# Start-up order of the first weight unit: its load, its high/low split across engines, and an early ScalarE activation

A Trainium2 kernel in raw Bass, reviewed for correctness before it was run.

## The reference

~~~python
import jax, jax.numpy as jnp
from jax import lax
import numpy as np
D_MODEL = 1024
BATCH = 1
SEQ = 512
DEPTH = 1
DEC_BATCH = 1
DEC_SEQ = 32
PAST_LEN = 1024
CHUNK = 64
D_MIX = D_MODEL
D_MLSTM = D_MIX // 2
D_RET = D_MIX - D_MLSTM
H_M = 4
H_R = 4
DH_M = D_MLSTM // H_M
DH_R = D_RET // H_R
D_FF = ((8 * D_MODEL // 3 + 255) // 256) * 256
D_IN = 4 * D_MLSTM + 4 * D_RET + 2 * H_M
ROPE_BASE = 10000.0
EPS = 1e-6
GN_EPS = 1e-5
LOG_GAMMA = np.log(1.0 - 2.0 ** (-5.0 - np.arange(H_R))).astype(np.float32)
kernel_name = "hymba_mlstm_retention_macaron_stream_step"
def rms_norm(x, g):
    xf = x.astype(jnp.float32)
    y = xf * lax.rsqrt(jnp.mean(xf * xf, axis=-1, keepdims=True) + EPS)
    return (y * g.astype(jnp.float32)).astype(x.dtype)
def swiglu(x, wg, wu, wd):
    return (jax.nn.silu(x @ wg) * (x @ wu)) @ wd
def heads(a, n_heads):
    b, s, _ = a.shape
    return a.reshape(b, s, n_heads, -1).transpose(0, 2, 1, 3)
def head_group_norm(h, g):
    mu = jnp.mean(h, axis=-1, keepdims=True)
    var = jnp.mean(jnp.square(h - mu), axis=-1, keepdims=True)
    hn = (h - mu) * lax.rsqrt(var + GN_EPS)
    b, nh, s, d = h.shape
    return hn.transpose(0, 2, 1, 3).reshape(b, s, nh * d) * g.astype(jnp.float32)
def rope(x, pos):
    half = x.shape[-1] // 2
    inv = ROPE_BASE ** (-jnp.arange(half, dtype=jnp.float32) / half)
    ang = pos.astype(jnp.float32)[:, None] * inv[None, :]
    cos, sin = jnp.cos(ang), jnp.sin(ang)
    x1, x2 = x[..., :half], x[..., half:]
    return jnp.concatenate([x1 * cos - x2 * sin, x1 * sin + x2 * cos], axis=-1)
def mlstm_chunk(carry, inp):
    C, n, m = carry
    q, k, v, ig, lf = inp
    L = q.shape[2]
    b = jnp.cumsum(lf, axis=-1)
    causal = jnp.tril(jnp.ones((L, L), dtype=bool))
    logw = jnp.where(causal, b[..., :, None] - b[..., None, :] + ig[..., None, :], -jnp.inf)
    log_prev = b + m[..., None]
    m_t = jnp.maximum(log_prev, jnp.max(logw, axis=-1))
    w = jnp.exp(logw - m_t[..., None])
    a = jnp.exp(log_prev - m_t)
    s = jnp.einsum('bhtd,bhsd->bhts', q, k) * w
    num = a[..., None] * jnp.einsum('bhtd,bhde->bhte', q, C) + jnp.einsum('bhts,bhse->bhte', s, v)
    den = a * jnp.einsum('bhtd,bhd->bht', q, n) + jnp.sum(s, axis=-1)
    h = num / jnp.maximum(jnp.abs(den), jnp.exp(-m_t))[..., None]
    m_last = m_t[..., -1]
    w_last = jnp.exp(b[..., -1:] - b + ig - m_last[..., None])
    a_last = jnp.exp(b[..., -1] + m - m_last)
    C_new = a_last[..., None, None] * C + jnp.einsum('bhs,bhsd,bhse->bhde', w_last, k, v)
    n_new = a_last[..., None] * n + jnp.einsum('bhs,bhsd->bhd', w_last, k)
    return (C_new, n_new, m_last), h
def retention_chunk(R, inp):
    q, k, v = inp
    L = q.shape[2]
    lg = jnp.asarray(LOG_GAMMA)
    idx = jnp.arange(L, dtype=jnp.float32)
    diff = idx[:, None] - idx[None, :]
    decay = jnp.where(diff >= 0, jnp.exp(lg[:, None, None] * jnp.maximum(diff, 0.0)), 0.0)
    scores = jnp.einsum('bhtd,bhsd->bhts', q, k) * decay
    inner = jnp.einsum('bhts,bhse->bhte', scores, v)
    cross = jnp.exp(lg[:, None] * (idx + 1.0))
    out = inner + cross[:, :, None] * jnp.einsum('bhtd,bhde->bhte', q, R)
    tail = jnp.exp(lg[:, None] * (L - 1.0 - idx))
    R_new = jnp.exp(lg * L)[:, None, None] * R + jnp.einsum('hs,bhsd,bhse->bhde', tail, k, v)
    return R_new, out
def chunked_scan(step, state, seqs, L):
    def to_blocks(a):
        bsz, nh, s = a.shape[:3]
        return jnp.moveaxis(a.reshape(bsz, nh, s // L, L, *a.shape[3:]), 2, 0)
    state, out = lax.scan(step, state, tuple(to_blocks(a) for a in seqs))
    out = jnp.moveaxis(out, 0, 2)
    bsz, nh, nc, l, d = out.shape
    return state, out.reshape(bsz, nh, nc * l, d)
def hybrid_mixer(hn, pos, C, n, m, R, w_in, b_gates, g_gn_mlstm, g_gn_ret, w_out):
    f32 = jnp.float32
    S = hn.shape[1]
    L = min(CHUNK, S)
    proj = jnp.einsum('bsd,de->bse', hn, w_in).astype(f32)
    sizes = [D_MLSTM] * 4 + [D_RET] * 4 + [H_M, H_M]
    offs = np.cumsum(sizes)[:-1].tolist()
    mq, mk, mv, mo, rq, rk, rv, rg, i_pre, f_pre = jnp.split(proj, offs, axis=-1)
    bg = b_gates.astype(f32)
    q = heads(mq, H_M)
    k = heads(mk, H_M) * (DH_M ** -0.5)
    v = heads(mv, H_M)
    ig = jnp.transpose(i_pre + bg[:H_M], (0, 2, 1))
    lf = jnp.transpose(jax.nn.log_sigmoid(f_pre + bg[H_M:]), (0, 2, 1))
    (C_new, n_new, m_new), h_m = chunked_scan(mlstm_chunk, (C, n, m), (q, k, v, ig, lf), L)
    y_m = jax.nn.sigmoid(mo) * head_group_norm(h_m, g_gn_mlstm)
    qr = rope(heads(rq, H_R), pos)
    kr = rope(heads(rk, H_R), pos) * (DH_R ** -0.5)
    vr = heads(rv, H_R)
    R_new, h_r = chunked_scan(retention_chunk, R, (qr, kr, vr), L)
    y_r = jax.nn.silu(rg) * head_group_norm(h_r, g_gn_ret)
    y = jnp.concatenate([y_m, y_r], axis=-1).astype(hn.dtype) @ w_out
    return y, (C_new, n_new, m_new, R_new)
def trunk_layer(x, pos, C, n, m, R, g_ffn1, w_ffn1_gate, w_ffn1_up, w_ffn1_down, g_mix, w_in, b_gates,
                g_gn_mlstm, g_gn_ret, w_out, g_ffn2, w_ffn2_gate, w_ffn2_up, w_ffn2_down):
    x = x + 0.5 * swiglu(rms_norm(x, g_ffn1), w_ffn1_gate, w_ffn1_up, w_ffn1_down)
    y, st = hybrid_mixer(rms_norm(x, g_mix), pos, C, n, m, R, w_in, b_gates, g_gn_mlstm, g_gn_ret, w_out)
    x = x + y
    x = x + 0.5 * swiglu(rms_norm(x, g_ffn2), w_ffn2_gate, w_ffn2_up, w_ffn2_down)
    return x, st
def setup_inputs(seed: int = 0) -> dict:
    key = jax.random.key(seed)
    ks = jax.random.split(key, 24)
    nrm = jax.random.normal
    gain = lambda k, d: 1.0 + 0.02 * nrm(k, (DEPTH, d), jnp.float32)
    b_gates = jnp.concatenate([
        0.1 * nrm(ks[10], (DEPTH, H_M), jnp.float32),
        jnp.linspace(3.0, 6.0, H_M, dtype=jnp.float32)[None, :] + 0.1 * nrm(ks[11], (DEPTH, H_M), jnp.float32)], axis=-1)
    return {
        "x_prompt": nrm(ks[0], (BATCH, SEQ, D_MODEL), jnp.float32),
        "x_sample": nrm(ks[1], (DEC_BATCH, DEC_SEQ, D_MODEL), jnp.float32),
        "state_mlstm_C": 0.1 * nrm(ks[2], (DEPTH, DEC_BATCH, H_M, DH_M, DH_M), jnp.float32),
        "state_mlstm_n": 0.1 * nrm(ks[3], (DEPTH, DEC_BATCH, H_M, DH_M), jnp.float32),
        "state_mlstm_m": 0.5 * nrm(ks[4], (DEPTH, DEC_BATCH, H_M), jnp.float32),
        "state_ret_R": 0.1 * nrm(ks[5], (DEPTH, DEC_BATCH, H_R, DH_R, DH_R), jnp.float32),
        "g_ffn1": gain(ks[6], D_MODEL),
        "w_ffn1_gate": nrm(ks[7], (DEPTH, D_MODEL, D_FF), jnp.float32) * D_MODEL ** -0.5,
        "w_ffn1_up": nrm(ks[8], (DEPTH, D_MODEL, D_FF), jnp.float32) * D_MODEL ** -0.5,
        "w_ffn1_down": nrm(ks[9], (DEPTH, D_FF, D_MODEL), jnp.float32) * D_FF ** -0.5,
        "g_mix": gain(ks[12], D_MODEL),
        "w_in": nrm(ks[13], (DEPTH, D_MODEL, D_IN), jnp.float32) * D_MODEL ** -0.5,
        "b_gates": b_gates,
        "g_gn_mlstm": gain(ks[14], D_MLSTM),
        "g_gn_ret": gain(ks[15], D_RET),
        "w_out": nrm(ks[16], (DEPTH, D_MIX, D_MODEL), jnp.float32) * D_MIX ** -0.5,
        "g_ffn2": gain(ks[17], D_MODEL),
        "w_ffn2_gate": nrm(ks[18], (DEPTH, D_MODEL, D_FF), jnp.float32) * D_MODEL ** -0.5,
        "w_ffn2_up": nrm(ks[19], (DEPTH, D_MODEL, D_FF), jnp.float32) * D_MODEL ** -0.5,
        "w_ffn2_down": nrm(ks[20], (DEPTH, D_FF, D_MODEL), jnp.float32) * D_FF ** -0.5,
        "g_final": 1.0 + 0.02 * nrm(ks[21], (D_MODEL,), jnp.float32),
    }
def reference(x_prompt, x_sample, state_mlstm_C, state_mlstm_n, state_mlstm_m, state_ret_R,
              g_ffn1, w_ffn1_gate, w_ffn1_up, w_ffn1_down, g_mix, w_in, b_gates, g_gn_mlstm, g_gn_ret,
              w_out, g_ffn2, w_ffn2_gate, w_ffn2_up, w_ffn2_down, g_final):
    f32 = jnp.float32
    Bp, Sp = x_prompt.shape[0], x_prompt.shape[1]
    pos_p = jnp.arange(Sp)
    pos_s = PAST_LEN + jnp.arange(x_sample.shape[1])
    hp, hs = x_prompt, x_sample
    new_p, new_s = [], []
    for l in range(DEPTH):
        w = (g_ffn1[l], w_ffn1_gate[l], w_ffn1_up[l], w_ffn1_down[l], g_mix[l], w_in[l], b_gates[l],
             g_gn_mlstm[l], g_gn_ret[l], w_out[l], g_ffn2[l], w_ffn2_gate[l], w_ffn2_up[l], w_ffn2_down[l])
        hp, sp = trunk_layer(hp, pos_p,
                             jnp.zeros((Bp, H_M, DH_M, DH_M), f32), jnp.zeros((Bp, H_M, DH_M), f32),
                             jnp.zeros((Bp, H_M), f32), jnp.zeros((Bp, H_R, DH_R, DH_R), f32), *w)
        hs, ss = trunk_layer(hs, pos_s,
                             state_mlstm_C[l].astype(f32), state_mlstm_n[l].astype(f32),
                             state_mlstm_m[l].astype(f32), state_ret_R[l].astype(f32), *w)
        new_p.append(sp)
        new_s.append(ss)
    y_prompt = rms_norm(hp, g_final)
    y_sample = rms_norm(hs, g_final)
    C_p = jnp.stack([s[0] for s in new_p])
    n_p = jnp.stack([s[1] for s in new_p])
    m_p = jnp.stack([s[2] for s in new_p])
    R_p = jnp.stack([s[3] for s in new_p])
    C_s = jnp.stack([s[0] for s in new_s])
    n_s = jnp.stack([s[1] for s in new_s])
    m_s = jnp.stack([s[2] for s in new_s])
    R_s = jnp.stack([s[3] for s in new_s])
    return (y_prompt, y_sample, C_p, n_p, m_p, R_p, C_s, n_s, m_s, R_s)
_drawn_inputs = setup_inputs
def setup_inputs(seed=0):
    import zlib
    import numpy as np
    out = dict(_drawn_inputs(seed))
    spreads = {}
    factors = {'g_ffn1': 3.336, 'g_gn_mlstm': 8.0, 'g_gn_ret': 7.545, 'g_ffn2': 8.0, 'g_final': 2.743}
    for name, (base, spread) in spreads.items():
        noise = np.random.default_rng([zlib.crc32(name.encode()), seed]).standard_normal(out[name].shape)
        drawn = base * np.exp(spread * noise) if base else spread * noise
        out[name] = __import__('jax').numpy.asarray(drawn.astype(out[name].dtype))
    for name, factor in factors.items():
        out[name] = (out[name] * factor).astype(out[name].dtype)
    return out
~~~

## The kernel before

This version passed the check below.

Parts that the change does not touch are left out, as marked.

~~~python
from contextlib import ExitStack
import numpy as np
import concourse.bass as bass
from concourse import mybir
ALU = mybir.AluOpType
ACT = mybir.ActivationFunctionType
F32 = mybir.dt.float32
F32R = mybir.dt.float32r
P = 128
H = 4
EPS = 1e-6
GN_EPS = 1e-5
PAST_LEN = 1024
ROPE_BASE = 10000.0
LOG_GAMMA = np.log(1.0 - 2.0 ** (-5.0 - np.arange(H))).astype(np.float32)
def shape_tables(tp, ts):
    t = tp + ts
    half = P // 2
    inv = (np.float32(ROPE_BASE) ** (-np.arange(half, dtype=np.float32) / half)).astype(np.float32)
    pos = np.concatenate([np.arange(tp), PAST_LEN + np.arange(ts)]).astype(np.float32)
    ang = inv[:, None] * pos[None, :]
    cos = np.cos(ang).astype(np.float32)
# ... lines 23 to 34 left out
def hybrid_trunk_step(nc, x_prompt, x_sample, state_mlstm_C, state_mlstm_n, state_mlstm_m, state_ret_R,
# ... lines 36 to 39 left out
    TP, D = x_prompt.shape[1], x_prompt.shape[2]
    TS = x_sample.shape[1]
    T = TP + TS
    TH = T // 2
    DT = D // P
    F = w_ffn1_gate.shape[2]
    FT = F // P
    NC = TP // P
    CH = [slice(c * P, (c + 1) * P) for c in range(NC)] + [slice(TP, T)]
    V1 = P + 1
    assert D == 8 * P and T % 2 == 0 and TH <= 512 and TP == 512 and TS == 32
    DOWN_K = [(0, 6), (6, 12), (12, 17), (17, FT)]
    U_F1 = 0
    U_D1 = U_F1 + 2 * FT
    U_GATE = U_D1 + 4 * DT
    U_IN = U_GATE + 1
    U_OUT = U_IN + 8 * H
    U_F2 = U_OUT + DT
    U_D2 = U_F2 + 2 * FT
    U_END = U_D2 + 4 * DT
    X_ORDER = (0, 1, NC, 2, 3)
    X_PIECES = [(c, half) for c in X_ORDER for half in ((0, 1) if c < NC else (0,))]
    LAST_CHUNKS = [(0, 1), (2, 3, NC)]
    LAST_COLS = [slice(0, 2 * P), slice(2 * P, T)]
    T_F1 = 0
    T_D1 = T_F1 + 2 * FT
    T_GATE = T_D1 + DT
    T_IN = T_GATE + 1
    T_OUT = T_IN + 8 * H
# ... lines 69 to 82 left out
    with ExitStack() as ctx:
# ... lines 84 to 88 left out
        def sem(name):
            return ctx.enter_context(nc.semaphore(name))
# ... lines 91 to 167 left out
        I_ROW, F_ROW, E_ROW, LF_ROW, M_ROW = range(5)
        B_ROW, BM_ROW = F_ROW, E_ROW
        M_PREV, M_OUT = 4, 9
        ACT_CHUNKS = (NC - 1, NC)
        COS, SIN, DECAY, CROSS = 0, T, 2 * T, 2 * T + H * P
        TAIL, TAIL_S = CROSS + H * P, CROSS + H * P + H
        dense = [ctx.enter_context(nc.psum_tensor(f"dense{n}", [P, 2, 512], F32)) for n in range(2)]
        X = ctx.enter_context(nc.psum_tensor("core_banks", [P, 4, 512], F32))
# ... lines 176 to 258 left out
        act_step = sem("act_step")
        dve_step = sem("dve_step")
        pool_step = sem("pool_step")
        def chained(eng, s):
            count = [0]
            def link(ins):
                count[0] += 1
                ins.then_inc(s, 1)
                eng.wait_ge(s, count[0])
            return link
        def w_rows(w):
            return w[0].rearrange("(k p) n -> p k n", p=P)
        ffns = [(U_F1, T_F1, U_D1, T_D1, w_ffn1_gate, w_ffn1_up, w_ffn1_down),
                (U_F2, T_F2, U_D2, T_D2, w_ffn2_gate, w_ffn2_up, w_ffn2_down)]
        block = ctx.enter_context(nc.Block())
        @block.sync
        def _(sp):
            def load_x(c):
                if c == NC - 1:
                    sp.dma_start(x_tok[:, c, 0:D // 2], x_prompt[0, CH[c], 0:D // 2]).then_inc(x_loaded[c], 16)
                    sp.dma_start(x_tok[:, c, D // 2:D], x_prompt[0, CH[c], D // 2:D]).then_inc(x_end_loaded, 16)
                elif c < NC:
                    sp.dma_start(x_tok[:, c, :], x_prompt[0, CH[c], :]).then_inc(x_loaded[c], 16)
                else:
                    sp.dma_start(x_tok[0:TS, c, :], x_sample[0, :, :]).then_inc(x_loaded[c], 16)
            load_x(0)
            load_x(1)
            sp.dma_start(w_raw[:, 0, :, :], w_rows(w_ffn1_gate)[:, :, 0:P]).then_inc(w_loaded[0], 16)
            load_x(NC)
            load_x(2)
            for n, g in enumerate((g_ffn1, g_mix, g_ffn2)):
                sp.dma_start(gain_rows[n * DT:(n + 1) * DT, :], g[0].rearrange("(k p) -> k p", p=P)).then_inc(gains_loaded, 16)
            sp.dma_start(gain_rows[G_FINAL:G_FINAL + DT, :], g_final.rearrange("(k p) -> k p", p=P)).then_inc(gains_loaded, 16)
            sp.dma_start(gain_rows[G_GN:G_GN + H, :], g_gn_mlstm[0].rearrange("(k p) -> k p", p=P)).then_inc(gains_loaded, 16)
            sp.dma_start(gain_rows[G_GN + H:G_GN + 2 * H, :], g_gn_ret[0].rearrange("(k p) -> k p", p=P)).then_inc(gains_loaded, 16)
            load_x(3)
            sp.dma_start(w_raw[:, 1, :, :], w_rows(w_ffn1_up)[:, :, 0:P]).then_inc(w_loaded[1], 16)
            sp.dma_start(row_small[:, 0:1], b_gates[0, 0:H].rearrange("(h a) -> h a", a=1)).then_inc(gates_loaded, 16)
            sp.dma_start(row_small[:, 1:2], b_gates[0, H:2 * H].rearrange("(h a) -> h a", a=1)).then_inc(gates_loaded, 16)
            sp.dma_start(row_small[:, 2:3], state_mlstm_m[0, 0].rearrange("(h a) -> h a", a=1)).then_inc(gates_loaded, 16)
            def load(i, s, step, source, nk):
                if s >= 2:
                    sp.wait_ge(w_lo_ready, s - 1 + step * i)
                sp.dma_start(w_raw[:, s % 2, 0:nk, :], source).then_inc(w_loaded[s % 2], 16)
            def ffn(u_base, d_base, w_gate, w_up, w_down):
                gate_v, up_v, down_v = w_rows(w_gate), w_rows(w_up), w_rows(w_down)
                if u_base == 0:
                    for u in range(2, 4):
                        load(0, u, 0, (gate_v, up_v)[u % 2][:, :, (u // 2) * P:(u // 2 + 1) * P], DT)
                    sp.dma_start(w_gates[:, :, :], w_rows(w_in)[:, :, 8 * H * P:8 * H * P + 2 * H]).then_inc(gates_loaded, 16)
                with sp.Fori(0 if u_base else 1, FT // 2) as i:
                    for u in range(4):
                        w = (gate_v, up_v)[u % 2]
                        col = i * (2 * P) + (u // 2) * P
                        sp.wait_ge(w_lo_ready, u_base + u - 1 + 4 * i)
                        sp.dma_start(w_raw[:, (u_base + u) % 2, :, :], w[:, :, bass.ds(col, P)])\
                          .then_inc(w_loaded[(u_base + u) % 2], 16)
                with sp.Fori(0, DT) as i:
                    for u, (a, b) in enumerate(DOWN_K):
                        load(i, d_base + u, 4, down_v[:, a:b, bass.ds(i * P, P)], b - a)
            ffn(U_F1, U_D1, w_ffn1_gate, w_ffn1_up, w_ffn1_down)
            in_v = w_rows(w_in)
            for h in range(2 * H):
                for u in range(4):
                    col = (h // H) * 4 * H * P + u * H * P + (h % H) * P
                    load(0, U_IN + 4 * h + u, 0, in_v[:, :, col:col + P], DT)
                if h == 0:
# ... lines 326 to 329 left out
                    for hh in range(H):
                        sp.dma_start(state_in[:, hh, P:V1], state_mlstm_n[0, 0, hh].rearrange("(d a) -> d a", a=1)).then_inc(state_loaded, 16)
            out_v = w_rows(w_out)
            for j in range(DT):
                load(0, U_OUT + j, 0, out_v[:, :, j * P:(j + 1) * P], DT)
# ... lines 335 to 355 left out
        def _(pe):
            def product(s, out, x_hi, x_lo, kts, start, stop, i=0, step=0, slot_k0=0, ready=None):
                for n, kt in enumerate(kts):
                    if ready is not None:
                        ready(kt)
                    k = kt - slot_k0
                    passes = [(w_hi, x_hi), (w_hi, x_lo), (w_lo, x_hi)]
                    for m, (w, x) in enumerate(passes):
                        for half in range(2):
                            last = nc.tensor.matmul(
                                out[:, half, 0:TH], w[:, s % 4, k, :], x(kt)[:, half * TH:(half + 1) * TH],
                                start=start and n == 0 and m == 0, stop=stop and n == len(kts) - 1 and m == 2)
                return last
            SUMS_K = DT // 2 + 1
# ... lines 370 to 386 left out
            def ffn(n, u_base, t_base, d_base, td_base, norm):
                def gate_up(i, s, g):
                    for u in range(4):
                        pe.wait_ge(w_lo_ready, s + u + 1 + 4 * i)
                        t = t_base + s - u_base + u
                        tile_free(t, i, 4)
# ... lines 393 to 403 left out
                def down(i, s, g):
                    for v in range(2):
# ... lines 406 to 409 left out
                        for u, (a, b) in enumerate(DOWN_K):
                            unit = s + 4 * v + u
                            pe.wait_ge(w_lo_ready, unit + 1 + 8 * i)
                            if u == 0:
                                tile_free(t, i, 2)
# ... lines 415 to 428 left out
            def last_tile(s, t):
                for part, cols in enumerate(LAST_COLS):
                    for u, (a, b) in enumerate(DOWN_K):
                        if part == 0:
                            pe.wait_ge(w_lo_ready, s + u + 1)
                            if u == 0:
                                tile_free(t)
# ... lines 436 to 459 left out
            for c, half in X_PIECES:
                if (c, half) == (NC - 1, 0):
                    pe.wait_ge(gains_loaded, 16 * 6)
                    nc.tensor.transpose(X[:, 3, 0:5 * DT], gain_rows[:, :], ident[0:5 * DT, 0:5 * DT]).then_inc(gains_moved, 1)
                pe.wait_ge(x_end_loaded if (c, half) == (NC - 1, 1) else x_loaded[c], 16)
                if c == NC:
                    for j in range(DT):
                        last = nc.tensor.transpose(X[:, 2, j * TS:(j + 1) * TS], x_tok[0:TS, c, j * P:(j + 1) * P],
                                                   ident[0:TS, 0:TS])
                else:
                    if c >= 2:
                        pe.wait_ge(x_taken, X_PIECES.index((c - 2, half)) + 1)
                    for k in range(DT // 2):
                        j = half * DT // 2 + k
# ... lines 474 to 537 left out
            def gate_columns():
# ... lines 539 to 545 left out
                last.then_inc(gate_cols_moved, 1)
            pe.wait_ge(w_lo_ready, U_GATE + 1)
            tile_free(T_GATE)
            product(U_GATE, dense[T_GATE % 2], *xg, range(SUMS_K), True, False, ready=xg_ready(1))
            norm_sums_of(1)
            product(U_GATE, dense[T_GATE % 2], *xg, range(SUMS_K, DT), False, True, ready=xg_ready(1)).then_inc(unit_done, 1)
            for h in range(2 * H):
                for u in range(4):
                    s, t = U_IN + 4 * h + u, T_IN + 4 * h + u
                    pe.wait_ge(w_lo_ready, s + 1)
                    tile_free(t)
                    if h == 0 and u == 2:
# ... lines 558 to 568 left out
            for j, part, step in ((0, range(0, 4), step_updates), (0, range(4, DT - 1), step_mix), (1, range(0, DT - 1), None),
                                  (2, range(0, 2), step_turn), (2, range(2, DT - 1), None)):
                if part[0] == 0:
                    pe.wait_ge(w_lo_ready, U_OUT + j + 1)
                    if j < 2:
                        tile_free(T_OUT + j)
# ... lines 575 to 585 left out
            for j in range(3, DT):
                pe.wait_ge(w_lo_ready, U_OUT + j + 1)
                tile_free(T_OUT + j)
                product(U_OUT + j, out_tile(j), y_hi, y_lo, range(DT), True, True).then_inc(unit_done, 1)
            ffn(1, U_F2, T_F2, U_D2, T_D2, 2)
        @block.scalar
        def _(act):
            link = chained(act, act_step)
            def split_hi(i, s, step):
                if s >= U_END:
                    return
                if s == U_GATE:
                    act.wait_ge(gates_loaded, 16 * 4)
                    act.wait_ge(gate_slots_zeroed, 2)
                    for n in range(2):
                        last = nc.scalar.activation(w_hi[:, s % 4, :, 32 * n:32 * n + H], w_gates[:, :, H * n:H * (n + 1)], ACT.Copy)
                    last.then_inc(w_hi_ready, 1)
                    return
                loads = len([m for m in range(s % 2, s + 1, 2) if m != U_GATE])
                act.wait_ge(w_loaded[s % 2], 16 * loads + 8 * step * i)
                source = w_raw[:, s % 2, 0:k_tiles(s), :]
                if s >= 4:
                    act.wait_ge(unit_done, s - 3 + step * i)
                nc.scalar.activation(w_hi[:, s % 4, 0:k_tiles(s), :], source, ACT.Copy).then_inc(w_hi_ready, 1)
            def square(j, norm):
                act.wait_ge(sq_added, DT * (norm - 1) + j)
                nc.scalar.activation(sq[:, :], xT[:, j, :], ACT.Square).then_inc(sq_ready, 1)
            def normed_hi(i, j, t, g, step):
                if t is not None:
# ... lines 615 to 618 left out
            def root(n):
                act.wait_ge(norm_sums, n + 1)
                nc.scalar.activation(rstd[:, :].rearrange("p (a b) -> p a b", a=2), X[:, 0:2, 0:TH], ACT.Sqrt, scale=1.0 / D,
                                     bias=eps[:, :]).then_inc(norm_root, 1)
            def ffn(n, u_base, t_base, d_base, td_base, norm):
                def gate_up(i, s, g):
# ... lines 625 to 650 left out
                        else:
                            act.wait_ge(evicted, td_base + j + 1 + 2 * i)
                            if j >= 2:
                                act.wait_ge(out_turned, j - 1 + 2 * i)
                            act.wait_ge(gains_ready, 1)
                            nc.scalar.activation(x_gain[:, j % 2, :], xT[:, j + 2 * i, :], ACT.Copy,
                                                 scale=gains[:, bass.ds(G_FINAL + j + 2 * i, 1)]).then_inc(x_gained, 1)
                groups(act, d_base, 4 * DT, 8, down)
            def last_part(part):
                cols, chunks = LAST_COLS[part], LAST_CHUNKS[part]
                act.wait_ge(last_part_taken, part + 1)
                act.wait_ge(out_turned, DT - 2)
                nc.scalar.activation(x_gain[:, (DT - 1) % 2, cols], xT[:, DT - 1, cols], ACT.Copy,
                                     scale=gains[:, G_FINAL + DT - 1:G_FINAL + DT]).then_inc(x_gained, 1)
                act.wait_ge(final_sums, part + 1)
                a = chunks[0]
                last = nc.scalar.activation(rms_tok[:, 0, a:a + 2], X[:, 0, a:a + 2], ACT.Sqrt, scale=1.0 / D, bias=eps[:, :])
                if NC in chunks:
                    last = nc.scalar.activation(rms_tok[0:TS, 0, NC:NC + 1], X[0:TS, 0, NC:NC + 1], ACT.Sqrt, scale=1.0 / D,
                                                bias=eps[0:TS, :])
                last.then_inc(final_root, 1)
                act.wait_ge(final_rstd, part + 1)
                act.wait_ge(out_taken, DT + part)
                c = chunks[1]
                nc.scalar.activation(y_tok[:, c, :], y_tok[:, c, :], ACT.Copy, scale=rms_tok[:, 1, c:c + 1])\
                    .then_inc(y_done[c], 1)
            act.wait_ge(consts_ready, 2)
            for n, c in enumerate(X_ORDER):
                act.wait_ge(x_loaded[c], 16)
                if c == NC - 1:
                    act.wait_ge(x_end_loaded, 16)
                if n:
                    act.wait_ge(x_summed, n)
                r = P if c < NC else TS
                nc.scalar.activation(x_squared[0:r, :], x_tok[0:r, c, :], ACT.Square, accum_out=x_sums[0:r, c:c + 1])\
                    .then_inc(x_summed, 1)
                if c == NC:
                    split_hi(0, 0, 0)
            act.wait_ge(gains_moved, 1)
            nc.scalar.activation(gains[:, :], X[:, 3, 0:5 * DT], ACT.Copy).then_inc(gains_ready, 1)
            for j in range(DT):
                act.wait_ge(x_taken, len(X_PIECES) - (j < DT // 2))
                normed_hi(0, j, None, G_FFN1, 0)
            split_hi(0, 1, 0)
            ffn(0, U_F1, T_F1, U_D1, T_D1, 0)
            def step_values(h):
                act.wait_ge(scores_done, h + 1)
                if h:
                    act.wait_ge(mixed_done, h)
                if h == 0:
                    act.wait_ge(mixer_consts, 1)
                if h == H:
                    act.wait_ge(table_loaded, 16)
                if h >= H:
                    nc.scalar.activation(k_tail[:, 0:NC, :], X[:, 0, :].rearrange("p (c d) -> p c d", c=NC), ACT.Copy,
                                         scale=table[:, TAIL + h - H:TAIL + h - H + 1])
                nc.scalar.activation(v_tok[:, 0:NC, 0:P], X[:, 1, :].rearrange("p (c d) -> p c d", c=NC), ACT.Copy)\
                    .then_inc(v_ready, 1)
            def step_gate(h):
                act.wait_ge(evicted, T_IN + 4 * h + 4)
                if h:
                    act.wait_ge(y_ready, h)
                nc.scalar.activation(gate_act[:, :], proj[:, h % 2, 3, :], ACT.Sigmoid if h < H else ACT.Silu)\
                    .then_inc(gate_act_ready, 1)
# ... lines 715 to 744 left out
            split_hi(0, U_IN + 2, 0)
            link(nc.scalar.activation(unused[:, :], eps[:, :], ACT.Exp))
            act.wait_ge(gates_biased, 1)
            link(nc.scalar.activation(rows[:, E_ROW, :], rows[:, F_ROW, :], ACT.Abs))
            link(nc.scalar.activation(rows[:, LF_ROW, :], rows[:, E_ROW, :], ACT.Exp, scale=-1.0))
            nc.scalar.activation(rows[:, E_ROW, :], rows[:, LF_ROW, :], ACT.Ln, bias=ones[0:H, 0:1]).then_inc(gates_ln, 1)
            link(nc.scalar.activation(unused[:, :], eps[:, :], ACT.Exp))
            for h in range(2 * H):
                for u in range(4):
# ... lines 754 to 788 left out
        def _(dve):
            link = chained(dve, dve_step)
            def split_lo(i, s, step):
                if s >= U_END:
                    return
                dve.wait_ge(w_hi_ready, s + 1 + step * i)
                if s == U_GATE:
                    for n in range(2):
                        last = nc.vector.tensor_tensor(w_lo[:, s % 4, :, 32 * n:32 * n + H], w_gates[:, :, H * n:H * (n + 1)],
                                                       w_hi[:, s % 4, :, 32 * n:32 * n + H].bitcast(F32), ALU.subtract)
                    last.then_inc(w_lo_ready, 1)
                    return
                nk = k_tiles(s)
                nc.vector.tensor_tensor(w_lo[:, s % 4, 0:nk, :], w_raw[:, s % 2, 0:nk, :],
                                        w_hi[:, s % 4, 0:nk, :].bitcast(F32), ALU.subtract).then_inc(w_lo_ready, 1)
            def normed_lo(i, j, norm, g, step):
                dve.wait_ge(xg_hi_ready, DT * norm + j + 1 + step * i)
                nc.vector.scalar_tensor_tensor(
                    xg_lo[:, j + step * i, :], xT[:, j + step * i, :], gains[:, bass.ds(g + j + step * i, 1)],
                    xg_hi[:, j + step * i, :].bitcast(F32), ALU.mult, ALU.subtract).then_inc(xg_lo_ready, 1)
            def invert_root(n):
                dve.wait_ge(norm_root, n + 1)
# ... lines 811 to 818 left out
            def ffn(n, u_base, t_base, d_base, td_base, norm):
                def gate_up(i, s, g):
                    for u in range(4):
                        split_lo(i, s + u + 2, 4)
                        t = t_base + s - u_base + u
                        j = 2 * g + u // 2
# ... lines 825 to 839 left out
                def down(i, s, g):
                    for v in range(2):
                        for u in range(4):
                            split_lo(i, s + 4 * v + u + 2, 8)
                        j = 2 * g + v
                        if n and j == DT - 1:
# ... lines 846 to 872 left out
                dve.wait_ge(out_turned, j + 1 + part)
                a = chunks[0]
                last = nc.vector.tensor_copy(y_tok[:, a:a + 2, j * P:(j + 1) * P],
                                             X[:, 2, a * P:(a + 2) * P].rearrange("p (c d) -> p c d", c=2))
                if NC in chunks:
                    last = nc.vector.tensor_copy(y_tok[0:TS, NC, j * P:(j + 1) * P], X[0:TS, 3, 0:P])
                last.then_inc(out_taken, 1)
                dve.wait_ge(final_root, part + 1)
                last = nc.vector.reciprocal(rms_tok[:, 1, a:a + 2], rms_tok[:, 0, a:a + 2])
                if NC in chunks:
                    last = nc.vector.reciprocal(rms_tok[0:TS, 1, NC:NC + 1], rms_tok[0:TS, 0, NC:NC + 1])
                last.then_inc(final_rstd, 1)
                dve.wait_ge(final_rstd, part + 1)
                dve.wait_ge(out_taken, DT + part)
                for c in (a, NC)[:1 + part]:
                    n = P if c < NC else TS
                    nc.vector.tensor_scalar(y_tok[0:n, c, :], y_tok[0:n, c, :], rms_tok[0:n, 1, c:c + 1], None, ALU.mult)\
                        .then_inc(y_done[c], 1)
            for n, (c, half) in enumerate(X_PIECES):
                dve.wait_ge(x_moved, n + 1)
                if c < NC:
                    tiles = dense[c % 2][:, half, :].rearrange("p (k d) -> p k d", d=P)
                    a = half * DT // 2
                    nc.vector.tensor_copy(xT[:, a:a + DT // 2, CH[c]], tiles).then_inc(x_taken, 1)
                else:
                    tiles = X[:, 2, 0:DT * TS].rearrange("p (k d) -> p k d", d=TS)
                    nc.vector.tensor_copy(xT[:, :, CH[c]], tiles).then_inc(x_taken, 1)
                if (c, half) == (2, 1):
                    split_lo(0, 0, 0)
            for j in range(DT):
                normed_lo(0, j, 0, G_FFN1, 0)
            split_lo(0, 1, 0)
            ffn(0, U_F1, T_F1, U_D1, T_D1, 0)
            def take(t, out, scale=None):
                if scale is None:
                    return nc.vector.tensor_tensor(split_cols(out), halves(dense[t % 2]), split_cols(rstd[:, :]), ALU.mult)
                return nc.vector.scalar_tensor_tensor(split_cols(out), halves(dense[t % 2]), scale, split_cols(rstd[:, :]),
                                                      ALU.mult, ALU.mult)
            def take_rotated(t, n):
                if n:
                    dve.wait_ge(rotated, n)
                else:
                    dve.wait_ge(tables_scaled, 1)
                tile = halves(dense[t % 2])
                nc.vector.tensor_tensor(split_cols(rot[:, 0, :]), tile, split_cols(table[:, COS:COS + T]), ALU.mult)
                for a, b in ((0, 64), (64, 0)):
                    last = nc.vector.tensor_tensor(split_cols(rot[a:a + 64, 1, :]), tile[b:b + 64],
                                                   split_cols(table[b:b + 64, SIN:SIN + T]), ALU.mult)
                last.then_inc(evicted, 1)
            def gate_rows_start():
                dve.wait_ge(unit_done, U_GATE + 1)
                tile = halves(dense[T_GATE % 2])
                nc.vector.tensor_tensor(split_cols(rows[:, I_ROW, :]), tile[0:H], split_cols(rstd[0:H, :]), ALU.mult)
                nc.vector.tensor_tensor(split_cols(rows[:, F_ROW, :]), tile[32:32 + H], split_cols(rstd[32:32 + H, :]), ALU.mult)\
                    .then_inc(evicted, 1)
                dve.wait_ge(evicted, T_GATE + 1)
# ... lines 929 to 934 left out
            def gate_rows_end():
                dve.wait_ge(gates_ln, 1)
                r = lambda n, cols=slice(0, T): rows[:, n, cols]
                link(nc.vector.scalar_tensor_tensor(r(LF_ROW), r(F_ROW), 0.0, r(E_ROW), ALU.min, ALU.subtract))
                nc.vector.tensor_tensor_scan(r(M_ROW, slice(0, TP)), r(LF_ROW, slice(0, TP)), r(I_ROW, slice(0, TP)), 0.0,
                                             ALU.add, ALU.max)
                nc.vector.tensor_tensor_scan(r(M_ROW, CH[NC]), r(LF_ROW, CH[NC]), r(I_ROW, CH[NC]), row_small[:, 2:3],
                                             ALU.add, ALU.max)
                for c in range(NC + 1):
                    n = P if c < NC else TS
                    last = nc.vector.tensor_tensor_scan(r(B_ROW, CH[c]), ones[0:H, 0:n], r(LF_ROW, CH[c]), 0.0, ALU.mult, ALU.add)
                link(last)
                dve.wait_ge(mixer_consts, 1)
                nc.vector.tensor_tensor(r(BM_ROW), r(B_ROW), r(M_ROW), ALU.subtract)
                nc.vector.tensor_tensor(row_cols[0:H, :], r(I_ROW), r(B_ROW), ALU.subtract)
                nc.vector.tensor_scalar(row_cols[32:32 + H, :], r(M_ROW), -1.0, None, ALU.mult)
                nc.vector.tensor_copy(row_small[:, M_PREV + 1:M_PREV + NC], rows[:, M_ROW, P - 1:TP - 1:P])\
# ... lines 952 to 974 left out
            def step_states(h):
# ... lines 976 to 984 left out
                nc.vector.scalar_tensor_tensor(state_s[:, h, :], sample_in, kept(NC, TS), X[:, 1, V1:2 * V1], ALU.mult, ALU.add)
                link(nc.vector.tensor_copy(chain[:, 0, :], add(0)))
                for c in range(1, NC):
                    out = chain[:, c, :] if c < NC - 1 else state_p[:, h, :]
# ... lines 989 to 1048 left out
            for h in range(2 * H):
                for u in range(4):
                    s, t = U_IN + 4 * h + u, T_IN + 4 * h + u
                    split_lo(0, s + 2, 0)
                    dve.wait_ge(unit_done, s + 1)
                    if h >= 2:
# ... lines 1055 to 1071 left out
            step_states(2 * H - 1)
            split_lo(0, U_OUT + 2, 0)
            step_norm(2 * H - 1)
            step_y(2 * H - 1)
            dve.wait_ge(y_hi_ready, 2 * H)
            nc.vector.tensor_tensor(y_lo(2 * H - 1), y_f[:, :], y_hi(2 * H - 1).bitcast(F32), ALU.subtract).then_inc(y_lo_ready, 1)
            split_lo(0, U_OUT + 3, 0)
            for j in range(3):
                add_residual(U_OUT + j, 0, 0, j, out_tile(j), 1.0, 0)
            for j in range(DT):
                if j > 1:
                    split_lo(0, U_OUT + j + 2, 0)
                if j > 2:
                    add_residual(U_OUT + j, 0, 0, j, out_tile(j), 1.0, 0)
                normed_lo(0, j, 2, G_FFN2, 0)
            ffn(1, U_F2, T_F2, U_D2, T_D2, 2)
        @block.gpsimd
        def _(pool):
            link = chained(pool, pool_step)
            def triangle(ap, pattern, op, fill, base=0, mult=1):
                return nc.gpsimd.affine_select(out=ap, in_=ap, compare_op=op, fill=fill, base=base, pattern=pattern,
                                               channel_multiplier=mult)
            link(nc.gpsimd.memset(ident[:, :], 0.0))
            link(triangle(ident[:, :], [[-1, P]], ALU.not_equal, 1.0))
            nc.gpsimd.memset(ones[:, :], 1.0).then_inc(consts_ready, 1)
            nc.gpsimd.memset(eps[:, :], EPS).then_inc(consts_ready, 1)
            def add_square(i, j, norm, step, reset=False):
                if reset:
                    pool.wait_ge(norm_sums, norm)
                    link(nc.gpsimd.memset(sq_sum[:, :], 0.0))
                pool.wait_ge(sq_ready, DT * (norm - 1) + j + 1 + step * i)
                if not reset:
                    pool.wait_ge(sq_added, DT * (norm - 1) + j + step * i)
                nc.gpsimd.tensor_tensor(sq_sum[:, :], sq_sum[:, :], sq[:, :], ALU.add).then_inc(sq_added, 1)
            def ffn(n, u_base, norm):
                def gate_up(i, s, g):
                    for v in range(2):
                        j = 2 * g + v
                        if g == 0 and v == 0:
                            pool.wait_ge(rstd_ready, norm + 1)
                        pool.wait_ge(silu_ready, FT * n + j + 1 + 2 * i)
                        nc.gpsimd.tensor_tensor(gate_r[:, :], gate_s[:, :], rstd[:, :], ALU.mult).then_inc(silu_scaled, 1)
                        pool.wait_ge(h_hi_ready, FT * n + j + 1 + 2 * i)
                        nc.gpsimd.tensor_tensor(h_lo[:, j + 2 * i, :], h_f[:, :], h_hi[:, j + 2 * i, :].bitcast(F32),
                                                ALU.subtract).then_inc(h_lo_ready, 1)
                groups(pool, u_base, 2 * FT, 4, gate_up)
                def down(i, s, g):
                    for v in range(2):
                        if n and 2 * g + v == DT - 1:
                            return
                        add_square(i, 2 * g + v, norm + 1, 2, reset=g == 0 and v == 0)
                        if n == 0 and g == DT // 2 - 1 and v == 0:
                            pool.wait_ge(unit_done, U_GATE - 3)
                            nc.gpsimd.memset(w_hi[:, U_GATE % 4, :, :].bitcast(F32), 0.0).then_inc(gate_slots_zeroed, 1)
                            nc.gpsimd.memset(w_lo[:, U_GATE % 4, :, :].bitcast(F32), 0.0).then_inc(gate_slots_zeroed, 1)
                groups(pool, u_base + 2 * FT, 4 * DT, 8, down)
            link(nc.gpsimd.memset(sq_sum[:, :], 0.0))
            for n, c in enumerate(X_ORDER):
                r = P if c < NC else TS
                pool.wait_ge(x_summed, n + 1)
                nc.gpsimd.tensor_scalar(sq_sum[0:r, CH[c]], ident[0:r, 0:r], x_sums[0:r, c:c + 1], None, ALU.mult)\
                    .then_inc(x_sums_spread, 1)
            ffn(0, U_F1, 0)
            pool.wait_ge(unit_done, U_GATE)
            link(nc.gpsimd.memset(mask[:, :], 0.0))
            link(triangle(mask[:, :], [[1, P]], ALU.is_ge, -1e30, mult=-1))
            link(nc.gpsimd.memset(sel[:, :, :], 1.0))
            link(triangle(sel[:, :, :], [[-1, H], [0, P]], ALU.is_equal, 0.0))
            nc.gpsimd.memset(row_cols[:, :], 0.0)
            nc.gpsimd.memset(neg_m_exp[:, :, :], 1.0)
            nc.gpsimd.memset(v_tok[:, :, P:V1], 1.0)
            nc.gpsimd.memset(small[:, 0, :], 1.0)
            nc.gpsimd.memset(mean_var[:, :, :], 0.0)
            nc.gpsimd.memset(small[:, 6, :], -0.5)
            nc.gpsimd.memset(state_in[:, H:2 * H, P:V1], 0.0).then_inc(mixer_consts, 1)
            def step_q_past(h):
                if h < H:
                    pool.wait_ge(past_ready, h + 1)
                    pool.wait_ge(evicted, T_IN + 4 * h + 1)
                else:
                    pool.wait_ge(rotated, 2 * (h - H) + 1)
                if h:
                    pool.wait_ge(mixed_done, h)
                if h < H:
                    nc.gpsimd.tensor_tensor(q_past[:, :], proj[:, h % 2, 0, :], past[:, :], ALU.mult).then_inc(q_past_ready, 1)
                    return
                grid = lambda ap: ap.rearrange("p (c d) -> p c d", c=NC)
                d = CROSS + (h - H) * P
                cross = table[:, d:d + P].rearrange("p (c d) -> p c d", c=1).broadcast_to([P, NC, P])
                nc.gpsimd.tensor_tensor(grid(q_past[:, 0:TP]), grid(proj[:, h % 2, 0, 0:TP]), cross, ALU.mult)
                nc.gpsimd.tensor_tensor(q_past[:, TP:T], proj[:, h % 2, 0, TP:T], table[:, d:d + TS], ALU.mult)\
                    .then_inc(q_past_ready, 1)
            def step_root(h):
                pool.wait_ge(var_ready, h + 1)
                nc.gpsimd.tensor_tensor(small[:, 3, :], small[:, 2, :], small[:, 6, :], ALU.pow).then_inc(root_ready, 1)
            def step_y_lo(h):
                pool.wait_ge(y_hi_ready, h + 1)
                nc.gpsimd.tensor_tensor(y_lo(h), y_f[:, :], y_hi(h).bitcast(F32), ALU.subtract).then_inc(y_lo_ready, 1)
            for h in range(2 * H):
                for u in range(4):
                    if h >= H and u < 2:
                        pool.wait_ge(evicted, T_IN + 4 * h + u + 1)
                        nc.gpsimd.tensor_tensor(proj[:, h % 2, u, :], rot[:, 0, :], rot[:, 1, :], ALU.add).then_inc(rotated, 1)
                    if h == 1 and u == 3:
                        pool.wait_ge(table_loaded, 16)
                        pool.wait_ge(rstd_ready, 2)
                        nc.gpsimd.tensor_tensor(table[:, COS:COS + T], table[:, COS:COS + T], rstd[:, :], ALU.mult)
                        nc.gpsimd.tensor_tensor(table[:, SIN:SIN + T], table[:, SIN:SIN + T], rstd[:, :], ALU.mult)\
                            .then_inc(tables_scaled, 1)
                    if h and u == 1:
# ... lines 1182 to 1190 left out
_INS = ['x_prompt', 'x_sample', 'state_mlstm_C', 'state_mlstm_n', 'state_mlstm_m', 'state_ret_R', 'g_ffn1',
        'w_ffn1_gate', 'w_ffn1_up', 'w_ffn1_down', 'g_mix', 'w_in', 'b_gates', 'g_gn_mlstm', 'g_gn_ret', 'w_out',
        'g_ffn2', 'w_ffn2_gate', 'w_ffn2_up', 'w_ffn2_down', 'g_final']
def kernel(**inputs):
# ... lines 1195 to 1206 left out
    for name, a in arrays.items():
        args.append(nc.dram_tensor(name, a.shape, _mybir.dt.from_np(a.dtype), kind="ExternalInput").ap())
    for i, shape in enumerate(outs):
        args.append(nc.dram_tensor(f"out_{i}", shape, _mybir.dt.float32, kind="ExternalOutput").ap())
# ... lines 1211 to 1214 left out
~~~

## The change

The change shortens the start of the kernel. The first gate-weight DMA is queued behind the sample tile and the third prompt tile, so the x tiles arrive sooner, and ScalarE makes the high part of that weight after squaring tile 2. The low part moves from VectorE to the otherwise idle GpSimd, so VectorE can go on evacuating transposed x tiles. A small `Square` on constants loads the activation table before the first x tile lands.

~~~diff
--- before.py
+++ after.py
@@ -282,11 +282,11 @@
                 else:
                     sp.dma_start(x_tok[0:TS, c, :], x_sample[0, :, :]).then_inc(x_loaded[c], 16)
             load_x(0)
             load_x(1)
-            sp.dma_start(w_raw[:, 0, :, :], w_rows(w_ffn1_gate)[:, :, 0:P]).then_inc(w_loaded[0], 16)
             load_x(NC)
             load_x(2)
+            sp.dma_start(w_raw[:, 0, :, :], w_rows(w_ffn1_gate)[:, :, 0:P]).then_inc(w_loaded[0], 16)
             for n, g in enumerate((g_ffn1, g_mix, g_ffn2)):
                 sp.dma_start(gain_rows[n * DT:(n + 1) * DT, :], g[0].rearrange("(k p) -> k p", p=P)).then_inc(gains_loaded, 16)
             sp.dma_start(gain_rows[G_FINAL:G_FINAL + DT, :], g_final.rearrange("(k p) -> k p", p=P)).then_inc(gains_loaded, 16)
             sp.dma_start(gain_rows[G_GN:G_GN + H, :], g_gn_mlstm[0].rearrange("(k p) -> k p", p=P)).then_inc(gains_loaded, 16)
@@ -674,8 +674,9 @@
                 c = chunks[1]
                 nc.scalar.activation(y_tok[:, c, :], y_tok[:, c, :], ACT.Copy, scale=rms_tok[:, 1, c:c + 1])\
                     .then_inc(y_done[c], 1)
             act.wait_ge(consts_ready, 2)
+            link(nc.scalar.activation(unused[:, :], eps[:, :], ACT.Square))
             for n, c in enumerate(X_ORDER):
                 act.wait_ge(x_loaded[c], 16)
                 if c == NC - 1:
                     act.wait_ge(x_end_loaded, 16)
@@ -683,9 +684,9 @@
                     act.wait_ge(x_summed, n)
                 r = P if c < NC else TS
                 nc.scalar.activation(x_squared[0:r, :], x_tok[0:r, c, :], ACT.Square, accum_out=x_sums[0:r, c:c + 1])\
                     .then_inc(x_summed, 1)
-                if c == NC:
+                if c == 2:
                     split_hi(0, 0, 0)
             act.wait_ge(gains_moved, 1)
             nc.scalar.activation(gains[:, :], X[:, 3, 0:5 * DT], ACT.Copy).then_inc(gains_ready, 1)
             for j in range(DT):
@@ -896,10 +897,8 @@
                     nc.vector.tensor_copy(xT[:, a:a + DT // 2, CH[c]], tiles).then_inc(x_taken, 1)
                 else:
                     tiles = X[:, 2, 0:DT * TS].rearrange("p (k d) -> p k d", d=TS)
                     nc.vector.tensor_copy(xT[:, :, CH[c]], tiles).then_inc(x_taken, 1)
-                if (c, half) == (2, 1):
-                    split_lo(0, 0, 0)
             for j in range(DT):
                 normed_lo(0, j, 0, G_FFN1, 0)
             split_lo(0, 1, 0)
             ffn(0, U_F1, T_F1, U_D1, T_D1, 0)
@@ -1130,8 +1129,12 @@
                 r = P if c < NC else TS
                 pool.wait_ge(x_summed, n + 1)
                 nc.gpsimd.tensor_scalar(sq_sum[0:r, CH[c]], ident[0:r, 0:r], x_sums[0:r, c:c + 1], None, ALU.mult)\
                     .then_inc(x_sums_spread, 1)
+                if c == 2:
+                    pool.wait_ge(w_hi_ready, 1)
+                    nc.gpsimd.tensor_tensor(w_lo[:, 0, :, :], w_raw[:, 0, :, :], w_hi[:, 0, :, :].bitcast(F32), ALU.subtract)\
+                        .then_inc(w_lo_ready, 1)
             ffn(0, U_F1, 0)
             pool.wait_ge(unit_done, U_GATE)
             link(nc.gpsimd.memset(mask[:, :], 0.0))
             link(triangle(mask[:, :], [[1, P]], ALU.is_ge, -1e30, mult=-1))
~~~

## The check

The check is the build for the chip, then a run in the instruction-level simulator with its race detector on. The run must end, and the outputs must be finite and agree with the reference within bounds. The ways it can end:

A. it passes
B. a data race: two accesses to the same memory (SBUF, PSUM or DRAM) that nothing orders, a PSUM bank conflict among them
C. a semaphore race: a wait that different increments can meet, or an increment or clear that is not ordered with a wait and can change what the wait sees
D. deadlock or hang: instructions wait on each other for ever, whether the build finds the cycle, the simulator stops, or the run times out
E. NaN or inf turns up in an output or on the way
F. wrong values: finite, but they differ from the reference by more than the check allows
G. a read of memory that was never written or still holds another tile's data, or an access out of bounds
H. the build refuses the kernel: no space, an operand or instruction that the hardware rules do not allow, or a check of the builder such as low-precision accumulation
I. the chip stops the program with an error

## The review, before the run

**`w_lo_ready` has two producers at start-up (least trusted).** Previously VectorE made every increment, in program order, so value n meant that units 0 to n-1 were split. Now GpSimd increments it for unit 0, and VectorE for unit 1 through `split_lo(0, 1, 0)` and for all later units. Every waiter still reads the value as a unit count:
- SP's `load(0, 2, ...)` waits for `w_lo_ready >= 1`, then overwrites `w_raw[:, 0]`, which GpSimd's subtract reads.
- PE waits for `s + u + 1`, which is 1 for unit 0, then reads `w_lo[:, 0]`.

These waits hold only if GpSimd's increment must precede VectorE's first one. The visible waits before VectorE's `split_lo(0, 1, 0)` are:
- `x_moved`, from PE. PE's piece loop depends on x loads, gain loads and `x_taken`.
- `xg_hi_ready`, from ScalarE. Behind it are `gains_moved` (PE), `gains_ready` (ScalarE) and `x_taken` (VectorE).
- `w_hi_ready >= 2`, from ScalarE's `split_hi(0, 1, 0)`, which needs `w_loaded[1] >= 16`. That load has no wait in front of it.

None comes from GpSimd after its constants. `x_sums_spread` would carry GpSimd's progress, but its natural consumer is the first norm sum. That sits in the FFN, after PE has already waited on `w_lo_ready`, and it does not gate `x_moved`. VectorE does not wait for `w_lo_ready >= 1` either.

The two increments are therefore unordered, and either can satisfy a wait for 1. If VectorE's came first, the DMA of unit 2 would overwrite `w_raw[:, 0]` under GpSimd's read, and PE would read an unfinished `w_lo[:, 0]`.

By time the expected order is likely. GpSimd's 1024-element two-input subtract takes about 2.2 µs at the Trainium skill's 2.6 cycles per element ("GPSIMD Engine Reference"). VectorE's unit 1 stands behind another `Square`, eight `normed_hi`/`normed_lo` pairs and the split of unit 1, several µs in all. Values would probably be right, but timing is not an order.

The contrast is `y_lo_ready`, which GpSimd and VectorE also share. There VectorE reuses the single `y_f`, which needs the earlier low parts finished. The new code has no such reuse.

**Counts.** Unit 0 gives one `w_hi_ready` and one `w_lo_ready`, as before. The old `split_lo(0, 0, 0)` is removed, so later totals and `Fori` thresholds do not shift.

**Deadlock.** The moved SP load has no wait. ScalarE increments `x_summed` for tile 2 before it waits on `w_loaded[0]`. GpSimd waits for `x_summed >= 4`, then `w_hi_ready >= 1`. No cycle was found.

**Slot reuse.** `w_raw[:, 0]`, `w_hi[:, 0]` and `w_lo[:, 0]` are safe if unit 0's increment is the one observed. ScalarE's unit 4 waits for `unit_done >= 1`, and PE's unit 0 comes after `w_lo_ready >= 1`. All of this rests on the ambiguous wait.

**Operands.** GpSimd touches only SBUF here. It already writes `h_lo` and `y_lo` with the same subtract against a bitcast high part, so dtypes are accepted. `k_tiles(0)` is `DT`, which matches the full-slot DMA and the slices.

**Early `Square`.** It follows `consts_ready >= 2`, so `eps` is written. It uses the same `unused`/`eps` pair as the later `Exp` warm-ups. `link` keeps its own count, so later `act_step` waits move with it.

**Uninitialised reads and numerics.** GpSimd reads `w_hi` after `w_hi_ready >= 1`, and that in turn follows the DMA of `w_raw`. The arithmetic is the same subtraction as before.

Nothing orders the GpSimd and VectorE increments of `w_lo_ready`. A race detector that asks which increments can meet a wait should report this first, before any data conflict on `w_raw`.

Chances: A 25%, B 9%, C 61%, D 1%, E 0.5%, F 1%, G 0.5%, H 1.5%, I 0.5%.
Forecast: C

## The result

The version failed with a semaphore race.

~~~text
SemaphoreRace: DVE (I-6941) increments semaphore 115:w_lo_ready from 1 to 2 and is not ordered after SP (I-130)'s wait for it >= 1, which can be met by Pool (I-8208) (incremented it to 1) and also by this update: on hardware the wait may pass after either.
~~~

## The repair

A later version passed the same check. Against the failing version:

~~~diff
--- before.py
+++ after.py
@@ -894,18 +894,19 @@
                 if c < NC:
                     tiles = dense[c % 2][:, half, :].rearrange("p (k d) -> p k d", d=P)
                     a = half * DT // 2
                     nc.vector.tensor_copy(xT[:, a:a + DT // 2, CH[c]], tiles).then_inc(x_taken, 1)
                 else:
                     tiles = X[:, 2, 0:DT * TS].rearrange("p (k d) -> p k d", d=TS)
                     nc.vector.tensor_copy(xT[:, :, CH[c]], tiles).then_inc(x_taken, 1)
             for j in range(DT):
                 normed_lo(0, j, 0, G_FFN1, 0)
+            dve.wait_ge(w_lo_ready, 1)
             split_lo(0, 1, 0)
             ffn(0, U_F1, T_F1, U_D1, T_D1, 0)
             def take(t, out, scale=None):
                 if scale is None:
                     return nc.vector.tensor_tensor(split_cols(out), halves(dense[t % 2]), split_cols(rstd[:, :]), ALU.mult)
                 return nc.vector.scalar_tensor_tensor(split_cols(out), halves(dense[t % 2]), scale, split_cols(rstd[:, :]),
                                                       ALU.mult, ALU.mult)
             def take_rotated(t, n):
                 if n:
~~~

## Why

**The fault.** The change gives `w_lo_ready` a second producer. Before it, VectorE made every visible increment in its own program order, so the value was a count of the split units.

The added lines let GpSimd publish unit 0:
- `nc.gpsimd.tensor_tensor(w_lo[:, 0, :, :], w_raw[:, 0, :, :], w_hi[:, 0, :, :].bitcast(F32), ALU.subtract)`
- `.then_inc(w_lo_ready, 1)`

VectorE loses its `split_lo(0, 0, 0)`, so its first increment is now `split_lo(0, 1, 0)`, for unit 1.

**How the message arises.** In the run, Pool moved the semaphore from 0 to 1 and DVE moved it from 1 to 2. The waiter is SP's load of unit 2. With `s = 2`, `step = 0` and `i = 0`, the line `sp.wait_ge(w_lo_ready, s - 1 + step * i)` asks for 1. Unit 3 asks for 2, and the first trip of the `Fori` after it, with `i` = 1, asks for 3. So unit 2 is the one printed SP load that fits "SP (I-130)'s wait for it >= 1".

A value of 1 was meant to say that unit 0 is split. Two increments could produce it, and nothing orders them:
- GpSimd waits for `x_summed` to reach 4 (tile 2 is fourth in `X_ORDER`) and for `w_hi_ready >= 1`.
- VectorE, before unit 1, waits on `x_moved`, on `xg_hi_ready` and on `w_hi_ready >= 2`. Nothing visible behind these needs GpSimd's subtract, and the checker found no ordering either.

If VectorE came first, SP could start the DMA of unit 2 into `w_raw[:, 0]` while GpSimd still reads it. PE's wait for unit 0, `pe.wait_ge(w_lo_ready, s + u + 1 + 4 * i)`, also equals 1 and would pass with `w_lo[:, 0]` unfinished.

**The repair.** One line is added in front of `split_lo(0, 1, 0)`: `dve.wait_ge(w_lo_ready, 1)`. VectorE has not incremented the semaphore at that point, so only GpSimd can satisfy this wait. VectorE's increment to 2 therefore always follows GpSimd's increment to 1.

SP's wait for 1 can still be observed after the value has reached 2, but by then unit 0 is finished in every case. From there VectorE is the only visible producer, and the value is again a count in unit order.

This cures the fault rather than silencing the check, because it adds the missing edge between the two producers. It closes no cycle in the printed lines. GpSimd's subtract depends on ScalarE's tile sums and its split of unit 0, and those depend on DMA loads and constants, not on VectorE's unit 1.

**What the repair keeps.** The repair leaves in place the later gate-weight DMA, the early `Square`, the `if c == 2` position of `split_hi(0, 0, 0)`, and the GpSimd subtract itself. That version passed, so none of these fails the check once the producers are ordered.

**What the evidence does not settle.** No run shows VectorE's increment arriving first, nor a wrong value from it. How much time the added wait costs is not shown.

## On a chip

It could do harm: if VectorE's unit 1 finished first, SP's DMA could overwrite `w_raw[:, 0]` under GpSimd's read, and PE could multiply by an unfinished `w_lo[:, 0]`, with wrong values as the result. This rests on the code and on the Trainium skill's overview, "Trainium Architecture — The Big Picture", which says that engines run in parallel and synchronise only through semaphores. The usual timing probably favours GpSimd, since VectorE has eight `normed_lo` calls and the split of unit 1 to do first, but no chip run is shown.

## The review in hindsight

The review was right, and it named the pair in the tool's message: GpSimd's and VectorE's increments of `w_lo_ready`, either of which can meet SP's wait for 1.

The deciding step was to stop reading the value as a count and ask who makes each increment. It then listed every visible wait in front of VectorE's `split_lo(0, 1, 0)`, traced each to its producer and found that "None comes from GpSimd after its constants." It also estimated that GpSimd would normally finish first, and refused to count that as ordering: "timing is not an order". The run shows exactly this case, with Pool first and the check failing all the same.

It chose between B and C correctly, expecting the semaphore report before any conflict on `w_raw`. It also pointed at the cure when it noted "VectorE does not wait for `w_lo_ready >= 1` either", which is the line that the repair adds. No real flaw stands out.

## What to carry to other kernels

When one step of a counted sequence moves to another engine, its semaphore gains a second producer, and the value by itself no longer says which steps are done. For each wait, list every increment that could reach its value, and look for a wait that orders the producers among themselves. An expected finishing order does not count: this run had the increments in the intended order and still failed. If no edge exists, one remedy is to let the second producer wait for the first one's value before it increments, as the repair does; check that no other increment can meet that wait and that it closes no cycle.
